# A change to a kernel

A Trainium2 kernel in Tile. Each change is traced through the code before it is run; then its result is given, and at the end why.

## The inputs

From the reference program:

~~~python
D_MODEL = 1024
BATCH = 1
SEQ = 256
DEPTH = 2
GRID_W = 64
CTX_LEN = 256
NORM_EPS = 1e-6
D_FF = 4 * D_MODEL
N_MOD = 6
SSD_HEADDIM = 64
SSD_HEADS = 16
SSD_INNER = SSD_HEADS * SSD_HEADDIM
SSD_GROUPS = 4
SSD_STATE = 128
SSD_CHUNK = 128
SSD_XBC = SSD_INNER + 2 * SSD_GROUPS * SSD_STATE
CONV_K = 3
GLA_HEADS = 8
GLA_DK = 64
GLA_DV = 128
GLA_KEY = GLA_HEADS * GLA_DK
GLA_VAL = GLA_HEADS * GLA_DV
GLA_GATE_RANK = 16
GLA_GATE_NORM = 16.0
HGRN_HEADS = 8
HGRN_DK = 128
HGRN_DV = 128
HGRN_WIDTH = HGRN_HEADS * HGRN_DV
S5_GROUP = 16
S5_GROUPS = 24
S5_WIDTH = S5_GROUPS * S5_GROUP
S5_STATE = 64
LIN_CHUNK = 64
EVEN_SPLITS = (SSD_INNER, SSD_XBC, 2 * SSD_HEADS, GLA_KEY, GLA_KEY, GLA_VAL, 2 * GLA_GATE_RANK, GLA_VAL)
ODD_SPLITS = (HGRN_WIDTH, HGRN_WIDTH, 2 * HGRN_WIDTH, HGRN_WIDTH, S5_WIDTH)
EVEN_IN = sum(EVEN_SPLITS)
ODD_IN = sum(ODD_SPLITS)
EVEN_MIX = SSD_INNER + GLA_VAL
ODD_MIX = HGRN_WIDTH + S5_WIDTH
kernel_name = 'hybrid_ssd_gla_hgrn2_s5_dit'
~~~

The reference program's inputs, by name, type and shape:

~~~text
x: float32 [1, 256, 1024]
c: float32 [1, 1024]
ctx: float32 [1, 256, 1024]
c_ctx: float32 [1024]
ada_w: float32 [2, 1024, 6144]
ada_b: float32 [2, 6144]
norm1_w: float32 [2, 1024]
norm2_w: float32 [2, 1024]
ssd_gla_w_in: float32 [1, 1024, 6208]
ssd_conv_w: float32 [1, 3, 3, 2048]
ssd_conv_b: float32 [1, 2048]
ssd_dt_bias: float32 [1, 2, 16]
ssd_a_log: float32 [1, 2, 16]
ssd_d: float32 [1, 16]
ssd_norm_w: float32 [1, 1024]
gla_gate_w: float32 [1, 2, 16, 512]
gla_gate_b: float32 [1, 2, 512]
gla_norm_w: float32 [1, 128]
ssd_gla_w_out: float32 [1, 2048, 1024]
hgrn_s5_w_in: float32 [1, 1024, 5504]
hgrn_lb_logits: float32 [2, 2, 1024]
hgrn_norm_w: float32 [1, 128]
s5_a_re: float32 [1, 2, 24, 64]
s5_a_im: float32 [1, 2, 24, 64]
s5_log_dt: float32 [1, 2, 24]
s5_b_re: float32 [1, 24, 64, 16]
s5_b_im: float32 [1, 24, 64, 16]
s5_c_re: float32 [1, 24, 16, 64]
s5_c_im: float32 [1, 24, 16, 64]
s5_d: float32 [1, 384]
s5_glu_w: float32 [1, 384, 384]
s5_glu_b: float32 [1, 384]
hgrn_s5_w_out: float32 [1, 1408, 1024]
mlp_w1: float32 [2, 1024, 4096]
mlp_w2: float32 [2, 4096, 1024]
final_norm_w: float32 [1024]
~~~

## The kernel

This version passes the check below. Parts that the changes do not touch are left out, as marked.

~~~python
import math
from contextlib import ExitStack
import numpy as np
import concourse.bass as bass
import concourse.tile as tile
from concourse import mybir
F32 = mybir.dt.float32
F32R = mybir.dt.float32r
I32 = mybir.dt.int32
AF = mybir.ActivationFunctionType
ALU = mybir.AluOpType
MUL, ADD, SUB, MIN, MAX = ALU.mult, ALU.add, ALU.subtract, ALU.min, ALU.max
PSUM = bass.MemoryType.PSUM
P = 128
T = 512
DM = 1024
EPS = 1e-6
RAW, HL = 4, 4
PD, PQ = 4, 4
QB, HB = 3, 12
EB, UB = 2, 2
S5R = 3
CB = 4
NALT = 100
NID = 8
DTM = 11
NF = 2
HACT = 2
ZN = 3, 1, 2, 2
ADN = 0, 6, 11, 0
WA = 0, 1
QP = -2, 1, 2, 5
VP = -2, -1, 0, -1
GP = -1, 0, 4, 6
SP = -2, -1, 1, 3, 3, 5
def emit(tc, A, out):
    nc = tc.nc
    V, S, G, PE, Q = nc.vector, nc.scalar, nc.gpsimd, nc.tensor, nc.sync
    top = ExitStack()
    def pool(name, bufs=1, side=None, stack=top, space=None):
        kw = dict(name=name, bufs=bufs, reuse_waits="tile")
        if side:
            kw["side"] = side
        if space is not None:
            kw["space"] = space
        return stack.enter_context(tc.tile_pool(**kw))
    cp = pool("const")
    hp = pool("acts")
    wp = pool("weights")
    pd = pool("psd", bufs=PD, space=PSUM)
    pq = pool("pss", bufs=PQ, space=PSUM)
    def tl(p, shape, tag, dt=F32, bufs=None):
        kw = dict(tag=tag, name=tag)
        if bufs is not None:
            kw["bufs"] = bufs
        return p.tile(list(shape), dt, **kw)
    def ps_d():
        return tl(pd, [P, T], "psd")
    def ps_s():
        return tl(pq, [P, T], "pss")
    def act(out_, in_, func, scale=1.0, bias=0.0):
        S.activation(out=out_, in_=in_, func=func, scale=scale, bias=bias)
    def tt(eng, o, a, b, op):
        eng.tensor_tensor(out=o, in0=a, in1=b, op=op)
    def ts(eng, o, a, s1, op0, s2=None, op1=None):
        if op1 is None:
            eng.tensor_scalar(out=o, in0=a, scalar1=s1, scalar2=None, op0=op0)
        else:
            eng.tensor_scalar(out=o, in0=a, scalar1=s1, scalar2=s2, op0=op0, op1=op1)
    def stt(eng, o, a, s, b, op0, op1):
        eng.scalar_tensor_tensor(out=o, in0=a, scalar=s, in1=b, op0=op0, op1=op1)
    def mm(o, l, r, start=True, stop=True):
        PE.matmul(o, lhsT=l, rhs=r, start=start, stop=stop, skip_group_check=True)
    def mm3(o, l, r, start, stop):
        mm(o, l[0], r[0], start, False)
        mm(o, l[0], r[1], False, False)
        mm(o, l[1], r[0], False, stop)
    def tr(o, i, rows=P):
        PE.transpose(o, i, ident[:rows, :rows])
# ... lines 80 to 85 left out
    def asel(o, i, op, fill, base=0, cm=-1, pat=1):
        G.affine_select(out=o, in_=i, pattern=[[pat, P]], compare_op=op, fill=fill, base=base,
                        channel_multiplier=cm)
# ... lines 89 to 96 left out
    def cumsum(o, x, d):
        n = x.shape[0]
        o, x = (t_ if d == 0 else t_[:, ::-1] for t_ in (o, x))
        V.tensor_tensor_scan(out=o, data0=rz[:n], data1=x, initial=0.0, op0=MUL, op1=ADD)
    def rows(ap, pat, **kw):
        return ap.rearrange(pat, **kw)
# ... lines 103 to 116 left out
    def row(dst, ap):
        G.dma_start(out=dst, in_=ap)
# ... lines 119 to 143 left out
    def small_t(src, dst, n):
        ps = ps_s()
        tr(ps[:, :n], src[:n], n)
        V.tensor_copy(dst[:, :n], ps[:, :n])
    def sigmoid_(buf):
        act(buf, buf, AF.Exp, scale=-1.0)
        act(buf, buf, AF.Ln, bias=1.0)
        act(buf, buf, AF.Exp, scale=-1.0)
# ... lines 152 to 158 left out
    def conv_w(tap, m):
        r = tap * 16 + m
        return vC[:, r:r + 1] if r < P else vB[:, 64 + r - P:65 + r - P]
    lo_eng = [V]
    lo_n = [0]
    def wtile(W, k0, kt, c0, n):
        raw = tl(wp, [P, kt, n], "wraw", bufs=RAW)
        Q.dma_start(out=raw, in_=W[k0 * P:(k0 + kt) * P, c0:c0 + n].rearrange("(k p) c -> p k c", p=P))
        return wsplit(raw, kt, n)
    def wsplit(raw, kt, n):
        hi = tl(wp, [P, kt, n], "whi", F32R, bufs=HL)
        lo = tl(wp, [P, kt, n], "wlo", F32R, bufs=HL)
        act(hi, raw, AF.Copy)
        eng = lo_eng[lo_n[0] % len(lo_eng)]
        lo_n[0] += 1
        tt(eng, lo, raw, hi, SUB)
        return hi, lo
    def ada_steps(l, g3, scratch):
        ps = ps_s()
        for k in range(8):
            for hf in range(2):
                raw = tl(wp, [P, 1024], "wraw", bufs=RAW)
                c0 = g3 * 2048 + 1024 * hf
                Q.dma_start(out=raw, in_=A["ada_w"][l, k * P:(k + 1) * P, c0:c0 + 1024])
                for g in range(2):
                    gg = 2 * hf + g
                    PE.matmul(ps[32 * gg:32 * gg + 32], lhsT=cs[:, k], rhs=raw[:, g * T:(g + 1) * T],
                              start=(k == 0), stop=(k == 7), skip_group_check=True,
                              tile_position=(0, 32 * gg))
            yield
        sb = scratch()
        act(sb, ps, AF.Copy)
        yield
        p2 = ps_s()
        for b in range(4):
            tr(p2[:, b * P:(b + 1) * P], sb[:, b * P:(b + 1) * P])
        src = p2.rearrange("p (b g r) -> p g b r", b=4, r=32)[:, :, :, 0:2]
        bias = vA[:, l * 48 + g3 * 16:l * 48 + g3 * 16 + 16].rearrange("p (g b) -> p g b", g=4)
        dst = mod[l][:, g3 * 16:g3 * 16 + 16].rearrange("p (g b) s -> p g b s", g=4)
# ... lines 198 to 200 left out
    def ada_all(scratch, *lg):
        for l, g3 in lg:
            yield from ada_steps(l, g3, scratch)
    def step(it, n=1):
        for _ in range(n):
            next(it, None)
    def drain(it):
        for _ in it:
            pass
    def mod_scale(o, l, which, ks):
        j = 8 if which == 1 else 32
        w = vA[:, 96 + 16 * (which - 1) + 8 * l:104 + 16 * (which - 1) + 8 * l]
        for s in range(2):
            stt(V, o[:, ks, s], mod[l][:, j:j + 8, s][:, ks], 1.0, w[:, ks], ADD, MUL)
    HALF = {1: slice(0, 256), 0: slice(256, 512)}
    def norm(pl, src, l, which, t0=0):
# ... lines 217 to 220 left out
        sh = mod[l][:, 0:8] if which == 1 else mod[l][:, 24:32]
        cut = lambda s: slice(HALF[s].start - t0, HALF[s].stop - t0)
        def stats(s, eng=None):
            ssq = ps_s()
            for k in range(8):
                sq = tl(pl, [P, 256], "nsa" if eng and k == 0 else "nsq", bufs=2)
                act(sq, src(k, cut(s)), AF.Square)
                if eng is None:
                    mm(ssq[:, :256], ones, sq, k == 0, k == 7)
                elif k == 0:
                    acc = sq
                else:
                    tt(eng, acc, acc, sq, ADD)
            if eng:
                mm(ssq[:, :256], ones, acc)
            r = rstd[s] = tl(pl, [P, 256], f"nrs{s}")
            act(r, ssq[:, :256], AF.Ln, scale=1.0 / DM, bias=eps)
            act(r, r, AF.Exp, scale=-0.5)
        def apply(s, ks=slice(0, 8)):
            if ks.start not in have:
                have.add(ks.start)
                mod_scale(scl, l, which, ks)
            a = cut(s)
            for k in range(ks.start, ks.stop):
                xh = tl(pl, [P, 256], "nxh", bufs=3)
                tt(V, xh, src(k, a), rstd[s], MUL)
                sc_, sh_ = scl[:, k, s:s + 1], sh[:, k, s:s + 1]
                act(hi[:, k, a], xh, AF.Identity, scale=sc_, bias=sh_)
                if k % NALT == 0:
                    act(xh, xh, AF.Identity, scale=sc_, bias=sh_)
                else:
                    ts(V, xh, xh, sc_, MUL, sh_, ADD)
                tt(V, lo[:, k, a], xh, hi[:, k, a], SUB)
        return (hi, lo), stats, apply
    def gemm_f(ps, w, xs, first=True, last=True):
        n_ = len(xs)
        for k, x in enumerate(xs):
            mm3(ps, (w[0][:, k], w[1][:, k]), x, first and k == 0, last and k == n_ - 1)
    def by_halves(jobs, mid=None):
        pss = [ps_d() for _ in jobs]
        for s in (1, 0):
            for ps, (w, xs, put) in zip(pss, jobs):
                gemm_f(ps[:, HALF[s]], w, xs(HALF[s]))
                put(s, ps)
            if s == 1 and mid:
                mid()
    def ktiles(x, a=slice(None)):
        return [(x[0][:, k, a], x[1][:, k, a]) for k in range(x[0].shape[1])]
    def gemm_t(W, c0, x, toks, put):
        w = [wtile(W, 4 * i, 4, c0, 256) for i in range(2)]
        for i, pair in enumerate(toks):
            ps = ps_d()
            for j, tok in enumerate(pair):
                t_ = slice(tok * P, (tok + 1) * P)
                for k in range(8):
                    wk = w[k // 4]
                    mm3(ps[:, 256 * j:256 * j + 256], (x[0][:, k, t_], x[1][:, k, t_]),
                        (wk[0][:, k % 4], wk[1][:, k % 4]), k == 0, k == 7)
            put(i, ps)
    xd = tc.dram_tile([8, P, T], F32, name="xd")
    xd2 = tc.dram_tile([8, P, 256], F32, name="xd2")
    acd = tc.dram_tile([2, 16, T], F32, name="acd")
    w1d = tc.dram_tile([2, 2, P, 12, P], F32, name="w1d")
    cld = tc.dram_tile([2, 2, P, 12, P], F32, name="cld")
    kcd = tc.dram_tile([384, 240], F32, name="kcd")
    phd = tc.dram_tile([3, P, 24, 64], F32, name="phd")
    def s5_setup(stack, side, eng):
        pl = pool("s5p", stack=stack, side=side)
        qb = ExitStack()
        plb = pool("s5ph", stack=qb, side=side)
        n_ = [0]
        def sm(shape=(P, 24)):
            n_[0] += 1
            return tl(pl, list(shape), f"v{n_[0]}")
        pr = sm((P, P))
        V.memset(pr, 0.0)
        S.dma_start(out=pr[0:24], in_=A["s5_a_re"][0].rearrange("d (a t) p -> (d a) (t p)", t=2))
        S.dma_start(out=pr[24:48], in_=A["s5_a_im"][0].rearrange("d (a t) p -> (d a) (t p)", t=2))
        ld = sm((24, 2, 1))
        S.dma_start(out=ld[:, :, 0], in_=A["s5_log_dt"][0].rearrange("d (a t) -> (d a) t", t=2))
        lr = sm((24, 2, 64))
        V.tensor_copy(lr, ld.to_broadcast([24, 2, 64]))
        bs = [sm((P, 12, 16)) for _ in range(2)]
        crow = [[sm((96, 2, 64)) for _ in range(2)] for _ in range(2)]
        for i, n_k in enumerate(("re", "im")):
            src = A["s5_b_" + n_k][0].rearrange("(a t) p c -> t p a c", t=2)
            for t2 in range(2):
                S.dma_start(out=bs[i][64 * t2:64 * t2 + 64], in_=src[t2])
            src = A["s5_c_" + n_k][0].rearrange("(a t) c p -> a c t p", t=2)
            for a in range(12):
                S.dma_start(out=crow[i][a // 6][16 * (a % 6):16 * (a % 6) + 16], in_=src[a])
        yield
        ps = ps_s()
# ... lines 314 to 317 left out
        are, aim, ldt = pv[:, 0:24], pv[:, 24:48], pv[:, 48:72]
        MAGIC = 12582912.0
        def rnd(o, x, c):
            ts(V, o, x, c, MUL)
            ts(V, o, o, MAGIC, ADD)
            ts(V, o, o, -MAGIC, ADD)
        def split(c, bits, n):
            r, parts = c, []
            for _ in range(n - 1):
                e_ = math.floor(math.log2(abs(r))) - bits + 1
                q_ = math.floor(r / 2.0 ** e_) * 2.0 ** e_
                parts.append(q_)
                r -= q_
            return parts + [r]
        def minus_k(r, k, parts):
            for c in parts:
                stt(V, r, k, -c, r, MUL, ADD)
        def vexp(o, x):
            k, r, q_ = sm(), sm(), sm()
            ki = tl(pl, [P, 24], f"vi{n_[0]}", I32)
            V.tensor_copy(r, x)
            ts(V, r, r, -87.0, MAX, 88.0, MIN)
            rnd(k, r, 1.0 / math.log(2.0))
            minus_k(r, k, split(math.log(2.0), 12, 3))
            ts(V, q_, r, 1.0 / 5040.0, MUL)
            for c in (720.0, 120.0, 24.0, 6.0, 2.0, 1.0):
                stt(V, q_, q_, 1.0 / c, r, ADD, MUL)
            ts(V, q_, q_, 1.0, ADD)
            ts(V, k, k, 127.0, ADD, 8388608.0, MUL)
            V.tensor_copy(ki, k)
            tt(V, o, q_, ki.bitcast(F32), MUL)
        delta, mag, x, cth, sth = sm(), sm(), sm(), sm(), sm()
        vexp(delta, ldt)
# ... lines 351 to 355 left out
        for mult in (4096.0, 1.0):
            rnd(k, x, 1.0 / (two_pi * mult))
            minus_k(x, k, [p_ * mult for p_ in split(two_pi, 11, 4)])
        ts(V, x, x, -math.pi, MAX, math.pi, MIN)
        ts(V, x, x, 0.5, MUL)
        tt(V, y2, x, x, MUL)
        f_ = math.factorial
        ts(V, s_, y2, 1.0 / f_(13), MUL)
        for n in (11, 9, 7, 5, 3):
            stt(V, s_, s_, (-1.0) ** ((n - 1) // 2) / f_(n), y2, ADD, MUL)
        stt(V, s_, s_, 1.0, x, ADD, MUL)
        ts(V, c_, y2, -1.0 / f_(14), MUL)
        for n in (12, 10, 8, 6, 4, 2):
            stt(V, c_, c_, (-1.0) ** (n // 2) / f_(n), y2, ADD, MUL)
        ts(V, c_, c_, 1.0, ADD)
        stt(V, sth, s_, 2.0, c_, MUL, MUL)
# ... lines 372 to 379 left out
        den, m1_, zr, zi, t_ = sm(), sm(), sm(), sm(), sm()
# ... lines 381 to 383 left out
        V.reciprocal(out=den, in_=den)
# ... lines 385 to 394 left out
        def cmul(orr, oi, ar, ai, br, bi, shape, nbi=None, eng=eng):
            n_e = int(np.prod(shape))
            names = " ".join(f"x{i}" for i in range(len(shape)))
            dims = {f"x{i}": v_ for i, v_ in enumerate(shape)}
            a_, b_ = (tl(plc, [P, 768], n)[:, :n_e].rearrange(f"p ({names}) -> p {names}", **dims) for n in ("cma", "cmb"))
            tt(eng, a_, ar, br, MUL)
            tt(eng, b_, ai, bi, MUL)
            tt(eng, orr, a_, b_, SUB)
            tt(eng, a_, ar, bi if nbi is None else nbi, MUL)
            tt(eng, b_, ai, br, MUL)
            tt(eng, oi, a_, b_, ADD if nbi is None else SUB)
        def pwr(i, j, n):
            cmul(pw[0][:, :, i + 1:i + 1 + n], pw[1][:, :, i + 1:i + 1 + n],
                 pw[0][:, :, 1:1 + n], pw[1][:, :, 1:1 + n],
                 pw[0][:, :, j:j + 1].to_broadcast([P, 24, n]), pw[1][:, :, j:j + 1].to_broadcast([P, 24, n]),
                 (24, n))
# ... lines 411 to 445 left out
        BB = [tl(pl, [P, 24, 16], f"BB{i}") for i in range(2)]
# ... lines 447 to 451 left out
        for _ in range(NID):
# ... lines 453 to 466 left out
        for d in range(2):
# ... lines 468 to 477 left out
            for a0 in range(0, 12, 4):
                sl = slice(a0, a0 + 4)
                Wt = [tl(pl, [P, 4, 8, 16], f"wt{i}") for i in range(2)]
                CL = [tl(pl, [P, 4, 9, 16], f"cl{i}") for i in range(2)]
# ... lines 482 to 511 left out
        G.dma_start(out=kcd.rearrange("(a p) x -> p a x", p=P), in_=kc.rearrange("p a j c -> p a (j c)"))
    def s5_run(pl, h, dst):
# ... lines 514 to 516 left out
        def put_u(f):
            def put(s, ps):
                a = HALF[s]
                if s == 0:
                    act(usb[:, f], ps[:, a], AF.Copy)
                V.tensor_copy(uj[:, f, :, a.start // 8:a.stop // 8], ps[:, a].rearrange("p (m j) -> p j m", j=8))
            return put
        by_halves([(wtile(W1i, 0, 8, 5120 + P * f, P), lambda a: ktiles(h, a), put_u(f)) for f in range(3)])
        ud = tc.dram_tile([384, 8, 64], F32, name="ud")
        U = tl(pl, [P, 24, 64], "U")
        S.dma_start(out=ud.rearrange("(a p) j m -> p a j m", p=P), in_=uj)
# ... lines 528 to 586 left out
        pss = [ps_s() for _ in range(2)]
        for t2 in range(2):
            TT = ring()
# ... lines 590 to 596 left out
        for d in range(2):
            for i in range(2):
                CL = ring()
# ... lines 600 to 620 left out
        S.dma_start(out=yj, in_=yd.rearrange("(a p) j m -> p a j m", p=P))
# ... lines 622 to 629 left out
        c0 = 2.0 * math.sqrt(2.0 / math.pi)
# ... lines 631 to 635 left out
        S.dma_start(out=gwt, in_=A["s5_glu_w"][0].rearrange("(k p) c -> p k c", p=P))
# ... lines 637 to 649 left out
        ps = ps_s()
# ... lines 651 to 656 left out
    W0 = A["ssd_gla_w_in"][0]
    W1i = A["hgrn_s5_w_in"][0]
# ... lines 659 to 662 left out
        ps = ps_s()
# ... lines 664 to 675 left out
        p2 = ps_s()
# ... lines 677 to 700 left out
    xtm = tl(xp, [P, 4, DM], "xtm")
    lay = ExitStack()
    l0 = pool("l0", stack=lay)
    vtm = tl(l0, [P, 4, DM], "vtm")
    sr = tl(l0, [P, 4, DM], "sr")
# ... lines 706 to 711 left out
    def dt_proj():
        raw = tl(wp, [P, 8, P], "wraw", bufs=RAW)
        V.memset(raw, 0.0)
        for i, c0 in enumerate((3072, 3088, 5152, 5168)):
            Q.dma_start(out=raw[:, :, 32 * i:32 * i + 16], in_=W0[:, c0:c0 + 16].rearrange("(k p) c -> p k c", p=P))
        w = wsplit(raw, 8, P)
        ps = ps_d()
        gemm_f(ps, w, ktiles(h))
        act(dlr, ps, AF.Copy)
# ... lines 721 to 749 left out
        sg = src
# ... lines 751 to 789 left out
        S.dma_start(out=acd[d], in_=ac[32 * d:32 * d + 16])
    dtm, acm, wts, eac, etot = (tl(s1, [P, 4, 64], n) for n in ("dtm", "acm", "wts", "eac", "etot"))
    ddt = tl(s1, [P, 4, 16], "ddt")
    ps = ps_s()
# ... lines 794 to 798 left out
    ps = ps_s()
# ... lines 800 to 816 left out
    def bcol(t, c, lo_, n, w):
        return t[:, c, lo_:lo_ + n].unsqueeze(2).to_broadcast([P, n, w])
    def state(d, c, prev):
        xw = tl(s2, [P, DM], "xw", bufs=1)
        tt(G, xw.rearrange("p (h d) -> p h d", h=16), xtm[:, c].rearrange("p (h d) -> p h d", h=16),
           bcol(wts, c, 32 * d, 16, 64), MUL)
        o = tl(s2, [P, DM], f"H{d}", bufs=2)
        for hf in range(2):
            ps = ps_s()
            for g in range(2):
                gg = 2 * hf + g
                mm(ps[:, 256 * g:256 * g + 256], btm[:, c, gg * P:(gg + 1) * P], xw[:, gg * 256:gg * 256 + 256])
            oh = o[:, hf * T:(hf + 1) * T]
            if prev is None:
                act(oh, ps, AF.Copy)
            else:
                tt(V, oh.rearrange("p (h d) -> p h d", h=8),
                   prev[:, hf * T:(hf + 1) * T].rearrange("p (h d) -> p h d", h=8),
                   bcol(etot, c, 32 * d + 8 * hf, 8, 64), MUL)
                tt(V, oh, oh, ps, ADD)
        return o
    def scan_out(c, hs):
# ... lines 839 to 841 left out
        Ssb = tl(s2, [P, 4, P], "Ssb", bufs=1)
        act(Ssb, S_ps.rearrange("p (g i) -> p g i", g=4), AF.Copy)
        sdt = tl(s2, [P, 4, P], "y", bufs=2)
        tt(G, sdt, Ssb, ident.unsqueeze(1).to_broadcast([P, 4, P]), MUL)
        sd = tl(s2, [P, 4, 1], "sd")
        V.tensor_reduce(out=sd, in_=sdt, axis=mybir.AxisListType.X, op=ADD)
# ... lines 848 to 851 left out
        for hf in range(2):
            yI = ps_s()
            for g in (2 * hf, 2 * hf + 1):
                R = []
# ... lines 856 to 858 left out
                X = tl(s2, [P, 4, P], "X")
                W_ = tl(s2, [P, 4, P], "W")
# ... lines 861 to 870 left out
                        act(X[:, h_], R[1][:, h_], AF.Identity, bias=nac[:, c, col:col + 1])
                    else:
                        ts(V, X[:, h_], R[1][:, h_], acm[:, c, 32 + col:33 + col], SUB)
                    stt(V, X[:, h_], R[0][:, h_], acm[:, c, col:col + 1], X[:, h_], SUB, MIN)
                act(X, X, AF.Exp)
                tt(V, X, X, W_, MUL)
                for h_ in range(4):
                    hh = 4 * g + h_
                    o_ = (g % 2) * 256 + h_ * 64
                    for q_ in (0, 64):
                        PE.matmul(yI[q_:q_ + 64, o_:o_ + 64], lhsT=X[:, h_, q_:q_ + 64], rhs=xtm[:, c, hh * 64:hh * 64 + 64], start=True, stop=True, skip_group_check=True, tile_position=(0, q_))
                yield
            xs = xtm[:, c, hf * T:(hf + 1) * T]
            xs3 = xs.rearrange("p (h d) -> p h d", h=8)
            tt(G, xs3, xs3, dsk[:, 8 * hf:8 * hf + 8].unsqueeze(2).to_broadcast([P, 8, 64]), MUL)
            tt(V, xs, xs, yI, ADD)
            for d in range(2):
                if hs[d] is None:
                    continue
                yX = ps_s()
                for g in range(2):
                    gg = 2 * hf + g
                    mm(yX[:, 256 * g:256 * g + 256], cT[:, gg, c * P:(c + 1) * P], hs[d][:, gg * 256:gg * 256 + 256])
                t1 = tl(s2, [P, T], "y", bufs=2)
                tt(V, t1.rearrange("p (h d) -> p h d", h=8), yX.rearrange("p (h d) -> p h d", h=8),
                   bcol(eac, c, 32 * d + 8 * hf, 8, 64), MUL)
                tt(G, xs, xs, t1, ADD)
    def silu_ps(pl, ps, tag, bufs):
        sg = tl(pl, [P, T], tag, bufs=bufs)
        ts(V, sg, ps, -44.0, MAX)
        sigmoid_(sg)
        tt(V, sg, sg, ps, MUL)
        return sg
    PAIRS = ((0, 1), (2, 3))
    def two(t):
        return t.rearrange("p (t c) -> p t c", t=2)
    scr = [lambda: tl(s2, [P, T], "y", bufs=2)]
    adn = [0]
    def counted(it):
        for _ in it:
            adn[0] += 1
            yield
    ad = counted(ada_all(lambda: scr[0](), (0, 1), (0, 2)))
    def v_r_proj():
        for ch in range(4):
            def put(i, ps, ch=ch):
                act(vtm[:, 2 * i:2 * i + 2, 256 * ch:256 * ch + 256], two(ps), AF.Copy)
            gemm_t(W0, 4128 + 256 * ch, h, PAIRS, put)
            yield
        for ch in range(4):
            def put(i, ps, ch=ch):
                sg = sr[:, 2 * i:2 * i + 2, 256 * ch:256 * ch + 256]
                ts(V, sg, two(ps), -44.0, MAX)
                sigmoid_(sg)
                tt(V, sg, sg, two(ps), MUL)
            gemm_t(W0, 5184 + 256 * ch, h, PAIRS, put)
            yield
    fill = v_r_proj()
    f1 = state(0, 0, None)
    b1 = state(1, 1, None)
    step(fill)
    def run_out(c, hs):
        for i, _ in enumerate(scan_out(c, hs)):
            if i % 2 == 1:
                step(fill)
    f2 = state(0, 1, f1)
    b2 = state(1, 0, b1)
    run_out(0, (None, b1))
    run_out(1, (f1, None))
    f3 = state(0, 2, f2)
    b3 = state(1, 3, b2)
    run_out(2, (f2, b3))
    run_out(3, (f3, b2))
    vr = fill
    s2s.close()
    ssd.close()
    def both(gens):
        out_, live = [None, None], [0, 1]
        while live:
            for d in list(live):
                try:
                    next(gens[d])
                except StopIteration as e_:
                    out_[d] = e_.value
                    live.remove(d)
        return out_
    def lin_elem(pl, d, gc, q_, k_, kscal, esc, o0, nm):
        no = 4 - o0
        n = no * P
        cumsum(gc, gc, d)
        yield
        g3 = gc.rearrange("p (c t) -> p c t", t=P)
        last, mid = (P - 1, 63) if d == 0 else (0, 64)
        v3 = lambda t, m=no: t[:, :m * P].rearrange("p (c t) -> p c t", t=P)
        ke = tl(pl, [P, T], "ke", bufs=EB)
        ns = 3 if d == 0 else 4
# ... lines 967 to 980 left out
        act(kt, gm, AF.Exp, scale=-esc)
        tt(V, qt, q_, qt, MUL)
        yield
        el, em = (tl(pl, [P, 4, 1], n_, bufs=2) for n_ in ("el", "em"))
        act(el, g3[:, :, last:last + 1], AF.Exp, scale=esc)
        act(em, g3[:, :, mid:mid + 1], AF.Exp, scale=esc)
        ps = ps_s()
        for i, c in enumerate((0, 1, 2) if d == 0 else (0, 1, 3)):
            tr(ps[:, i * P:(i + 1) * P], ke[:, c * P:(c + 1) * P])
        kd = tl(pl, [P, 384], nm + "kd", bufs=UB)
        act(kd, ps[:, :384], AF.Copy)
        yield
        kl = k_[:, o0 * P:]
# ... lines 994 to 999 left out
    def lin_states(pl, d, kd, el, em, vsl, nh, o0, nm):
# ... lines 1001 to 1003 left out
        for i in range(3):
            c, nx = seq[i], seq[i + 1]
            ps = ps_s()[:, i * P:(i + 1) * P]
            at = min(c, 2) * P
            for hh in range(nh):
                mm(ps[hh * dk:(hh + 1) * dk], kd[:, at + hh * dk:at + (hh + 1) * dk], vsl(c, hh))
            s_ = tl(pl, [P, P], "su", bufs=3)
            if prev is None:
                act(s_, ps, AF.Copy)
            else:
                stt(V, s_, prev, el[:, c], ps, MUL, ADD)
            prev = s_
            if nx >= o0:
                sts[nx] = tl(pl, [P, P], f"{nm}st{nx}", bufs=UB)
                act(sts[nx], s_, AF.Copy, scale=em[:, nx])
            yield
        return sts
    def att_pair(att, d, slots):
        for i, (r, kt, qt, c0) in enumerate(slots):
            o = i * P
            A_, B_ = slice(c0, c0 + 64), slice(c0 + 64, c0 + P)
            if d == 0:
                mm(att[0:64, o:o + P], kt[r, A_], qt[r, c0:c0 + P])
                mm(att[64:P, o + 64:o + P], kt[r, B_], qt[r, B_])
            else:
                mm(att[0:64, o:o + 64], kt[r, A_], qt[r, A_])
                mm(att[64:P, o:o + P], kt[r, B_], qt[r, c0:c0 + P])
    def masked(pm, d, att, n):
        a3 = att[:, :n * P].rearrange("p (s i) -> p s i", s=n)
        m = (mf if d == 0 else mb).bitcast(I32).unsqueeze(1)
        if d == 0:
            V.copy_predicated(pm[0:64], m[0:64].to_broadcast([64, n, P]), a3[0:64])
            V.copy_predicated(pm[64:P, :, 64:P], m[64:P, :, 64:P].to_broadcast([64, n, 64]), a3[64:P, :, 64:P])
        else:
            V.copy_predicated(pm[0:64, :, 0:64], m[0:64, :, 0:64].to_broadcast([64, n, 64]), a3[0:64, :, 0:64])
            V.copy_predicated(pm[64:P], m[64:P].to_broadcast([64, n, P]), a3[64:P])
    def new_masks(pl, n):
        pm = [tl(pl, [P, n, P], f"pm{d}") for d in range(2)]
        for d in range(2):
            G.memset(pm[d], 0.0)
        return pm
    def lin_out(pl, pm, units, o_dst):
        n = len(units)
        if n == 2:
            a_ = ps_s()
            att = [a_[:, d * 256:] for d in range(2)]
        else:
            att = [ps_s(), ps_s()]
        for d in range(2):
            att_pair(att[d], d, [u_[d] for u_ in units])
        for d in range(2):
            masked(pm[d], d, att[d], n)
        pa = tl(pl, [P, n, P], "pa", bufs=2)
        tt(G, pa, pm[0], pm[1], ADD)
        o = ps_s()
        for i, u_ in enumerate(units):
            os_ = o[:, i * P:(i + 1) * P]
            inter = [x_ for x_ in u_[3:] if x_ is not None]
            for j, (qd_, s_) in enumerate(inter):
                mm(os_, qd_, s_, j == 0, False)
            mm(os_, pa[:, i], u_[2], not inter, True)
        o_dst(o)
    def rstd_small(t_, n):
        act(t_, t_, AF.Ln, scale=1.0 / n, bias=eps)
        act(t_, t_, AF.Exp, scale=-0.5)
    gla = ExitStack()
    g1 = pool("gla", stack=gla)
    g2 = pool("gla2", bufs=1, stack=gla)
    gw = tl(g1, [P, T], "gw")
    for d in range(2):
        S.dma_start(out=gw[64 + 32 * d:80 + 32 * d], in_=A["gla_gate_w"][0, d])
    pmask = new_masks(g1, 4)
    ssq = tl(g1, [P, 4, 4], "ssqz")
    osq = tl(g1, [P, 4, 8], "osq")
    def z_proj():
        for g in range(4):
            def put(i, ps, g=g):
                sg = silu_ps(g2, ps, "sg", 1)
                ys = xtm[:, 2 * i:2 * i + 2, 256 * g:256 * g + 256]
                tt(G, ys, ys, two(sg), MUL)
                for j in range(2):
                    S.activation(out=sg[:, 256 * j:256 * j + 256], in_=ys[:, j], func=AF.Square,
                                 accum_out=ssq[:, 2 * i + j, g:g + 1])
            gemm_t(W0, 256 * g, h, PAIRS, put)
            yield
        rstd_small(ssq, 256)
        for c in range(4):
            y3 = xtm[:, c].rearrange("p (g f) -> p g f", g=4)
            tt(V, y3, y3, ssq[:, c].unsqueeze(2).to_broadcast([P, 4, 256]), MUL)
        yield
    def vr_z():
        yield from vr
        yield from z_proj()
    fill = vr_z()
    def gla_w(t_):
        return [wtile(W0, 0, 8, c0 + P * t_, P) for c0 in (3104, 3616)]
    def gla_in(t_, ws):
        qk = []
        for w, sc in zip(ws, (0.125, 1.0)):
            ps = ps_d()
            gemm_f(ps, w, ktiles(h))
            d_ = tl(g2, [P, T], "gq" if sc != 1.0 else "gk", bufs=QB)
            act(d_, ps, AF.Copy, scale=sc)
            qk.append(d_)
        def chain(d):
            ps = ps_s()
            b0 = 64 + 32 * d
            mm(ps, gw[b0:b0 + 16, t_ * P:(t_ + 1) * P], dlr[b0:b0 + 16])
            gb = vB[:, 24 + 4 * d + t_:25 + 4 * d + t_]
            e1 = tl(g2, [P, T], "ge1", bufs=2)
            act(e1, ps, AF.Abs, bias=gb)
            yield
            act(e1, e1, AF.Exp, scale=-1.0)
            yield
            act(e1, e1, AF.Ln, bias=1.0)
            lg = tl(g2, [P, T], "gc", bufs=2)
            ts(V, lg, ps, gb, ADD, 0.0, MIN)
            yield
            tt(V, lg, lg, e1, SUB)
            yield
            nm = f"g{d}"
            qt, kt, kd, el, em = yield from lin_elem(g2, d, lg, qk[0], qk[1], None, 1.0 / 16.0, 0, nm)
            sts = yield from lin_states(g2, d, kd, el, em, lambda c, hh: vtm[:, c, (2 * t_ + hh) * P:(2 * t_ + hh + 1) * P],
                                        2, 0, nm)
            return qt, kt, sts
        return both([chain(d) for d in range(2)])
    def gla_out(t_, el_):
        for hh in range(2):
            units = []
            r = slice(64 * hh, 64 * hh + 64)
            hd_ = 2 * t_ + hh
            hs_ = slice(hd_ * P, (hd_ + 1) * P)
            for c in range(4):
                cs_ = slice(c * P, (c + 1) * P)
                un = [(r, el_[0][1], el_[0][0], c * P), (r, el_[1][1], el_[1][0], c * P), vtm[:, c, hs_]]
                for d in range(2):
                    s_ = el_[d][2].get(c)
                    un.append(None if s_ is None else (el_[d][0][r, cs_], s_[r]))
                units.append(un)
            def put(o, hs_=hs_, hd_=hd_):
                o3 = o.rearrange("p (c f) -> p c f", c=4)
                ov = vtm[:, :, hs_]
                act(ov, o3, AF.Copy)
                sq = tl(g2, [P, 4, P], "pa", bufs=2)
                tt(G, sq, ov, ov, MUL)
                tt(G, ov, ov, sr[:, :, hs_], MUL)
                V.tensor_reduce(out=osq[:, :, hd_:hd_ + 1], in_=sq, axis=mybir.AxisListType.X, op=ADD)
                rstd_small(osq[:, :, hd_:hd_ + 1], 128)
                tt(V, ov, ov, osq[:, :, hd_:hd_ + 1].to_broadcast([P, 4, P]), MUL)
            lin_out(g2, pmask, units, put)
    scr[0] = lambda: tl(g2, [P, T], "ge1", bufs=2)
    lo_eng[:] = [V, V, G]
    cur = gla_in(0, gla_w(0))
    wn = gla_w(1)
    for t_ in range(4):
        step(fill, ZN[t_])
        nxt = gla_in(t_ + 1, wn) if t_ < 3 else None
        wn = gla_w(t_ + 2) if t_ < 2 else None
        step(ad, ADN[t_])
        if t_ == 3:
            drain(fill)
            step(ad, max(0, 10 - adn[0]))
        gla_out(t_, cur)
        cur = nxt
    gla.close()
    lo_eng[:] = [V]
    WO = A["ssd_gla_w_out"][0]
    mgs = ExitStack()
    mg = pool("mixg", stack=mgs, side="right")
    scr[0] = lambda: tl(mg, [P, T], "adasb")
    for part, src in enumerate((xtm, vtm)):
        if part == 0:
            mx = [tl(hp, [P, 8, T], n, F32R) for n in ("hhi", "hlo")]
        else:
            mx = [tl(mg, [P, 8, T], n, F32R) for n in ("mgh", "mgl")]
        for f in range(8):
# ... lines 1180 to 1182 left out
            nw = vB[:, 16 + f:17 + f] if part == 0 else vB[:, 96:97]
            act(mx[0][:, f], ps, AF.Copy, scale=nw)
            stt(V, mx[1][:, f], ps, nw, mx[0][:, f], MUL, SUB)
        if part == 0:
            xT = tl(xp, [P, 8, T], "xtm")
            S.dma_start(out=xT, in_=xd.rearrange("k p t -> p k t"))
        def add_out(m):
            def put(s, ps):
                a = HALF[s]
                stt(V, xT[:, m, a], ps[:, a], mod[0][:, 16 + m, s:s + 1], xT[:, m, a], MUL, ADD)
            return put
# ... lines 1194 to 1212 left out
    def relu2(pl, ps, n, sq_eng):
        r = tl(pl, [P, T], "mr", bufs=2)[:, :n]
        act(r, ps, AF.Relu)
        tt(sq_eng, r, r, r, MUL)
        hi, lo = (tl(pl, [P, n], t, F32R, bufs=HB) for t in ("hidh", "hidl"))
        act(hi, r, AF.Copy)
        tt(V, lo, r, hi, SUB)
        return hi, lo
    def mlp(pl, l, h, x, extra, mid):
        W1, W2 = A["mlp_w1"][l], A["mlp_w2"][l]
        hid = {}
        def up(k):
            w = wtile(W1, 0, 8, k * P, P)
            ps = ps_d()
            gemm_f(ps, w, ktiles(h))
            hid[k] = relu2(pl, ps, T, V)
            step(extra)
        def add_out(m):
            def put(s, ps):
                a = HALF[s]
                stt(V, x[:, m, a], ps[:, a], mod[l][:, 40 + m, s:s + 1], x[:, m, a], MUL, ADD)
            return put
        def keep(k):
            def put(s, ps):
                if s == 0:
                    hid[k] = relu2(pl, ps, T, V)
            return put
        by_halves([(wtile(W1, 0, 8, k * P, P), lambda a: ktiles(h, a), keep(k)) for k in range(4)])
        for k in range(4, 8):
            up(k)
        for q in range(4):
            hq = lambda a: [(hid[k][0][:, a], hid[k][1][:, a]) for k in range(8 * q, 8 * q + 8)]
            for k in range(8 * q + 8, min(8 * q + 12, 32)):
                up(k)
            for m in range(4 if q == 3 else 8):
                w = wtile(W2, 8 * q, 8, m * P, P)
                ps = ps_d()
                gemm_f(ps, w, hq(slice(0, T)))
                for s in (1, 0):
                    add_out(m)(s, ps)
                step(extra)
            for k in range(8 * q + 12, min(8 * q + 16, 32)):
                up(k)
        drain(extra)
        by_halves([(wtile(W2, 24, 8, m * P, P), hq, add_out(m)) for m in range(4, 8)], mid)
    ml = ExitStack()
    mp = pool("mlp", stack=ml)
    s5s = ExitStack()
    s5i = s5_setup(s5s, "right", G)
    def background():
        ad = ada_all(lambda: tl(mp, [P, T], "mr", bufs=2), (1, 0), (1, 1), (1, 2))
        for i in range(30):
            step(s5i)
            yield
            step(ad)
            yield
        for _ in s5i:
            yield
        s5s.close()
    np_ = ExitStack()
    def next_norm():
        n1 = pool("norm", stack=np_)
        r = norm(n1, lambda k, a: xT[:, k, a], 1, 1)
        nn.extend(r)
        r[1](1, G)
        r[2](1)
# ... lines 1279 to 1285 left out
    S.dma_start(out=xd2.rearrange("k p t -> p k t"), in_=xT[:, :, 256:])
    lx.close()
    lay = ExitStack()
    l1 = pool("l1", stack=lay)
    hl = (h[0][:, :, 256:], h[1][:, :, 256:])
    ym = [tl(l1, [P, 3, 256], n, F32R) for n in ("ymh", "yml")]
    vtm = tl(l1, [P, 4, DM], "vtm")
    qs = tl(l1, [P, 8, 256], "qs")
    sgl = tl(l1, [P, 2, DM], "sgl")
    sx = ExitStack()
    s5 = s5_run(pool("s5run", stack=sx, side="right"), h, ym)
    lo_eng[:] = [V]
    step(s5)
    hg = ExitStack()
    h1 = pool("hgrn", stack=hg)
    lg_ = vB[:, 32:64].rearrange("p (l r) -> p l r", l=2)
    lbm, lbs, lb, omlb = (tl(h1, [P, 16], n) for n in ("lbm", "lbs", "lb", "omlb"))
    lbe = tl(h1, [P, 2, 16], "lbe")
    tt(V, lbm, lg_[:, 0], lg_[:, 1], MAX)
    for l in range(2):
        tt(V, lbe[:, l], lg_[:, l], lbm, SUB)
    act(lbe, lbe, AF.Exp)
    tt(V, lbs, lbe[:, 0], lbe[:, 1], ADD)
    V.reciprocal(out=lbs, in_=lbs)
    for l in range(2):
        tt(V, lbe[:, l], lbe[:, l], lbs, MUL)
    tt(V, lb, lbe[:, 0], lbe[:, 1], ADD)
    tt(V, lb, lb, lbe[:, 0], SUB)
    ts(V, omlb, lb, -1.0, MUL, 1.0, ADD)
    osq = tl(h1, [P, 2, 8], "osq1")
    def q_proj(ch):
        ps = ps_d()
        for mi in range(2):
            w = wtile(W1i, 0, 8, 256 * ch + P * mi, P)
            gemm_f(ps[:, 256 * mi:256 * mi + 256], w, ktiles(hl))
        q_ = qs[:, 2 * ch:2 * ch + 2]
        ts(V, q_, two(ps), -44.0, MAX)
        sigmoid_(q_)
        tt(V, q_, q_, two(ps), MUL)
    def v_proj(ch):
        def put(i, ps):
            act(vtm[:, 2 * i:2 * i + 2, 256 * ch:256 * ch + 256], two(ps), AF.Copy)
        gemm_t(W1i, 1024 + 256 * ch, h, PAIRS, put)
    def g_proj(ch):
        def put(i, ps):
            g_ = sgl[:, :, 256 * ch:256 * ch + 256]
            ts(V, g_, two(ps), -44.0, MAX)
            sigmoid_(g_)
            tt(V, g_, g_, two(ps), MUL)
        gemm_t(W1i, 4096 + 256 * ch, h, ((2, 3),), put)
    def hgrn_in(hd_):
        def chain(d):
            r = 8 * d + hd_
            w = wtile(W1i, 0, 8, 2048 + P * r, P)
            ps = ps_d()
            gemm_f(ps, w, ktiles(h))
            E = tl(h2, [P, T], "hE", bufs=2)
            act(E, ps, AF.Exp, scale=-1.0)
            yield
            ts(V, E, E, 1.8e19, MIN)
            L = tl(h2, [P, T], "hL", bufs=2)
            yield
            act(L, E, AF.Ln, bias=1.0)
            yield
            act(L, L, AF.Exp, scale=-1.0)
            yield
            tt(V, E, E, L, MUL)
            act(L, L, AF.Ln, scale=omlb[:, r:r + 1], bias=lb[:, r:r + 1])
            yield
            nm = f"h{d}"
            qt, kt, kd, el, em = yield from lin_elem(h2, d, L, qs[:, hd_], E, omlb[:, r:r + 1], 1.0, 2, nm)
            hs_ = slice(hd_ * P, (hd_ + 1) * P)
            sts = yield from lin_states(h2, d, kd, el, em, lambda c, _: vtm[:, c, hs_], 1, 2, nm)
            return qt, kt, sts
        return both([chain(d) for d in range(2)])
    def hgrn_out(hd_, res):
        units = []
        hs_ = slice(hd_ * P, (hd_ + 1) * P)
        r = slice(0, P)
        f_, b_ = res
        for c in (2, 3):
            cs_ = slice((c - 2) * P, (c - 1) * P)
            units.append([(r, f_[1], f_[0], (c - 2) * P), (r, b_[1], b_[0], (c - 2) * P), vtm[:, c, hs_],
                          (f_[0][:, cs_], f_[2][c]), (b_[0][:, cs_], b_[2][c])])
        def put(o):
            sq = tl(h2, [P, 2, P], "pa", bufs=2)
            for c in range(2):
                S.activation(out=sq[:, c], in_=o[:, c * P:(c + 1) * P], func=AF.Square,
                             accum_out=osq[:, c, hd_:hd_ + 1])
            rstd_small(osq[:, :, hd_:hd_ + 1], 128)
            for c in range(2):
                stt(V, vtm[:, 2 + c, hs_], o[:, c * P:(c + 1) * P], osq[:, c, hd_:hd_ + 1], sgl[:, c, hs_], MUL, MUL)
        lin_out(h2, pmask, units, put)
    def projs(slot):
        for f_, at in ((q_proj, QP), (v_proj, VP), (g_proj, GP)):
            for ch in range(4):
                if at[ch] == slot:
                    f_(ch)
        for a_ in SP:
            if a_ == slot:
                step(s5)
    projs(-2)
    projs(-1)
    h2 = pool("hgrn2", bufs=1, stack=hg)
    pmask = new_masks(h2, 2)
    lo_eng[:] = [V, V, G]
    def y_out(b):
        w = wtile(WO, 8, 3, 256 * b, 256)
        for i in range(2):
            gemm_f(po[b][:, HALF[1 - i]], [w_[:, :, i * P:(i + 1) * P] for w_ in w], ktiles(ym), i == 0, False)
    cur = hgrn_in(0)
    WO = A["hgrn_s5_w_out"][0]
    for hd_ in range(8):
        projs(hd_)
        nxt = hgrn_in(hd_ + 1) if hd_ < 7 else None
        if hd_ == 7:
            drain(s5)
            po = [ps_d() for _ in range(4)]
            for b in range(4):
                y_out(b)
        hgrn_out(hd_, cur)
        cur = nxt
    hg.close()
    sx.close()
    lo_eng[:] = [V]
    xL = tl(pool("xl", side="right"), [P, 8, 256], "xL")
    S.dma_start(out=xL, in_=xd2.rearrange("k p t -> p k t"))
    mx = [tl(hp, [P, 8, T], n, F32R).rearrange("p k t -> p (k t)")[:, :8 * 256].rearrange("p (k t) -> p k t", t=256)
          for n in ("hhi", "hlo")]
    def head_out(f):
        ps = ps_s()
        for c in range(2):
            tr(ps[:, c * P:(c + 1) * P], vtm[:, 2 + c, f * P:(f + 1) * P])
        act(mx[0][:, f], ps[:, :256], AF.Copy, scale=vB[:, 97:98])
        stt(V, mx[1][:, f], ps[:, :256], vB[:, 97:98], mx[0][:, f], MUL, SUB)
    kx = ktiles(mx)
    for f in range(6):
        head_out(f)
    for m in range(8):
        w = wtile(WO, 0, 6, m * P, P)
        gemm_f(po[m // 2][:, HALF[1 - m % 2]], w, kx[:6], False, False)
    for f in range(6, 8):
        head_out(f)
    for b in range(2):
        w = wtile(WO, 6, 2, 512 * b, 512)
        for i in range(4):
            m = 4 * b + i
# ... lines 1433 to 1437 left out
    n1 = pool("norm", stack=np_)
    h, stats, apply = norm(n1, lambda k, a: xL[:, k, a], 1, 2, 256)
    stats(0)
    apply(0)
# ... lines 1442 to 1445 left out
    G.dma_start(out=fw, in_=A["final_norm_w"].partition_broadcast(P))
    W1, W2 = A["mlp_w1"][1], A["mlp_w2"][1]
    hh_, hl_ = (tl(mp, [P, 32, 256], n, F32R) for n in ("hh1", "hl1"))
    for k in range(32):
        w = wtile(W1, 0, 8, k * P, P)
        ps = ps_d()[:, :256]
        gemm_f(ps, w, ktiles(h, slice(0, 256)))
        r = tl(mp, [P, 256], "mr", bufs=2)
        act(r, ps, AF.Relu)
        tt(G, r, r, r, MUL)
        act(hh_[:, k], r, AF.Copy)
        tt(V, hl_[:, k], r, hh_[:, k], SUB)
    ssq = ps_s()
    xo = tl(mp, [P, 2, DM], "xo")
    acc = tl(mp, [P, 256], "acc")
    hk = ktiles((hh_, hl_))
    for m in range(8):
        ps = ps_d()[:, :256]
        for kq in range(4):
            w = wtile(W2, 8 * kq, 8, m * P, P)
            gemm_f(ps, w, hk[8 * kq:8 * kq + 8], kq == 0, kq == 3)
        stt(V, xL[:, m], ps, mod[1][:, 40 + m, 0:1], xL[:, m], MUL, ADD)
        sq = acc if m == 0 else tl(mp, [P, 256], "mr", bufs=2)
        act(sq, xL[:, m], AF.Square)
        p2 = ps_s()
        if m > 6:
            for c in range(2):
                for i, s_ in enumerate((acc, sq)):
                    mm(ssq[:, c:c + 1], s_[:, c * P:(c + 1) * P], ones[:, 0:1], i == 0, i == 1)
        elif m:
            tt(G, acc, acc, sq, ADD)
        for c in range(2):
            tr(p2[:, c * P:(c + 1) * P], xL[:, m, c * P:(c + 1) * P])
        ms_ = slice(m * P, (m + 1) * P)
        tt(V, xo[:, :, ms_], p2[:, :256].rearrange("p (c f) -> p c f", c=2),
           fw[:, ms_].unsqueeze(1).to_broadcast([P, 2, P]), MUL)
    rs = tl(mp, [P, 2], "rs")
# ... lines 1483 to 1485 left out
    for hf in range(2):
# ... lines 1487 to 1493 left out
_INS = ['x', 'c', 'ctx', 'c_ctx', 'ada_w', 'ada_b', 'norm1_w', 'norm2_w', 'ssd_gla_w_in', 'ssd_conv_w', 'ssd_conv_b',
# ... lines 1495 to 1497 left out
def kernel(**inputs):
# ... lines 1499 to 1502 left out
    for name in _INS:
        a = np.ascontiguousarray(inputs[name])
        arrays[f"in_{name}_dram"] = a
        A[name] = nc.dram_tensor(f"in_{name}_dram", a.shape, mybir.dt.from_np(a.dtype), kind="ExternalInput").ap()
    out = nc.dram_tensor("out_0_dram", (1, 256, DM), F32, kind="ExternalOutput").ap()
# ... lines 1508 to 1512 left out
~~~

## The check

Each version is built for the chip and then run in the instruction-level simulator with its race detector on. The run must end, and the outputs must be finite and agree with the reference within bounds. A version can fail by a data race, a semaphore race, a deadlock, NaN or inf, wrong values, a read of memory that it has not written, or a refusal by the build. The simulator fills memory that was never written with NaN and refuses most reads of bytes that still belong to an earlier tile. Tile gives a tile its slot at its first write; tiles of one tag take their slots in the order in which the code first writes them, while other ready work may be reordered; a deadlock over slots is found when the kernel is built.

## Change 1, to the kernel above

~~~diff
--- before.py
+++ after.py
@@ -30,8 +30,8 @@
 ADN = 0, 6, 11, 0
 WA = 0, 1
 QP = -2, 1, 2, 5
-VP = -2, -1, 0, -1
-GP = -1, 0, 4, 6
+VP = -2, -1, -1, 0
+GP = -1, 0, 3, 4
 SP = -2, -1, 1, 3, 3, 5
 def emit(tc, A, out):
     nc = tc.nc
@@ -267,16 +267,18 @@
     def ktiles(x, a=slice(None)):
         return [(x[0][:, k, a], x[1][:, k, a]) for k in range(x[0].shape[1])]
     def gemm_t(W, c0, x, toks, put):
-        w = [wtile(W, 4 * i, 4, c0, 256) for i in range(2)]
-        for i, pair in enumerate(toks):
-            ps = ps_d()
-            for j, tok in enumerate(pair):
+        pss = [ps_d() for _ in toks]
+        for hf in range(2):
+            w = [wtile(W, 4 * hf + 2 * i, 2, c0, T) for i in range(2)]
+            for i, tok in enumerate(toks):
                 t_ = slice(tok * P, (tok + 1) * P)
-                for k in range(8):
-                    wk = w[k // 4]
-                    mm3(ps[:, 256 * j:256 * j + 256], (x[0][:, k, t_], x[1][:, k, t_]),
-                        (wk[0][:, k % 4], wk[1][:, k % 4]), k == 0, k == 7)
-            put(i, ps)
+                for k in range(4):
+                    kk = 4 * hf + k
+                    mm3(pss[i], (x[0][:, kk, t_], x[1][:, kk, t_]),
+                        (w[k // 2][0][:, k % 2], w[k // 2][1][:, k % 2]), kk == 0, kk == 7)
+                if hf == 1:
+                    put(i, pss[i])
+            yield
     xd = tc.dram_tile([8, P, T], F32, name="xd")
     xd2 = tc.dram_tile([8, P, 256], F32, name="xd2")
     acd = tc.dram_tile([2, 16, T], F32, name="acd")
@@ -901,9 +903,7 @@
         sigmoid_(sg)
         tt(V, sg, sg, ps, MUL)
         return sg
-    PAIRS = ((0, 1), (2, 3))
-    def two(t):
-        return t.rearrange("p (t c) -> p t c", t=2)
+    ALL = (0, 1, 2, 3)
     scr = [lambda: tl(s2, [P, T], "y", bufs=2)]
     adn = [0]
     def counted(it):
@@ -912,19 +912,16 @@
             yield
     ad = counted(ada_all(lambda: scr[0](), (0, 1), (0, 2)))
     def v_r_proj():
-        for ch in range(4):
+        for ch in range(2):
+            c5 = slice(T * ch, T * ch + T)
+            yield from gemm_t(W0, 4128 + T * ch, h, ALL, lambda i, ps: act(vtm[:, i, c5], ps, AF.Copy))
+        for ch in range(2):
             def put(i, ps, ch=ch):
-                act(vtm[:, 2 * i:2 * i + 2, 256 * ch:256 * ch + 256], two(ps), AF.Copy)
-            gemm_t(W0, 4128 + 256 * ch, h, PAIRS, put)
-            yield
-        for ch in range(4):
-            def put(i, ps, ch=ch):
-                sg = sr[:, 2 * i:2 * i + 2, 256 * ch:256 * ch + 256]
-                ts(V, sg, two(ps), -44.0, MAX)
+                sg = sr[:, i, T * ch:T * ch + T]
+                ts(V, sg, ps, -44.0, MAX)
                 sigmoid_(sg)
-                tt(V, sg, sg, two(ps), MUL)
-            gemm_t(W0, 5184 + 256 * ch, h, PAIRS, put)
-            yield
+                tt(V, sg, sg, ps, MUL)
+            yield from gemm_t(W0, 5184 + T * ch, h, ALL, put)
     fill = v_r_proj()
     f1 = state(0, 0, None)
     b1 = state(1, 1, None)
@@ -1076,16 +1073,15 @@
     ssq = tl(g1, [P, 4, 4], "ssqz")
     osq = tl(g1, [P, 4, 8], "osq")
     def z_proj():
-        for g in range(4):
-            def put(i, ps, g=g):
+        for ch in range(2):
+            def put(i, ps, ch=ch):
                 sg = silu_ps(g2, ps, "sg", 1)
-                ys = xtm[:, 2 * i:2 * i + 2, 256 * g:256 * g + 256]
-                tt(G, ys, ys, two(sg), MUL)
+                ys = xtm[:, i, T * ch:T * ch + T]
+                tt(G, ys, ys, sg, MUL)
                 for j in range(2):
-                    S.activation(out=sg[:, 256 * j:256 * j + 256], in_=ys[:, j], func=AF.Square,
-                                 accum_out=ssq[:, 2 * i + j, g:g + 1])
-            gemm_t(W0, 256 * g, h, PAIRS, put)
-            yield
+                    S.activation(out=sg[:, 256 * j:256 * j + 256], in_=ys[:, 256 * j:256 * j + 256], func=AF.Square,
+                                 accum_out=ssq[:, i, 2 * ch + j:2 * ch + j + 1])
+            yield from gemm_t(W0, T * ch, h, ALL, put)
         rstd_small(ssq, 256)
         for c in range(4):
             y3 = xtm[:, c].rearrange("p (g f) -> p g f", g=4)
@@ -1319,20 +1315,22 @@
             w = wtile(W1i, 0, 8, 256 * ch + P * mi, P)
             gemm_f(ps[:, 256 * mi:256 * mi + 256], w, ktiles(hl))
         q_ = qs[:, 2 * ch:2 * ch + 2]
-        ts(V, q_, two(ps), -44.0, MAX)
+        p2 = ps.rearrange("p (t c) -> p t c", t=2)
+        ts(V, q_, p2, -44.0, MAX)
         sigmoid_(q_)
-        tt(V, q_, q_, two(ps), MUL)
-    def v_proj(ch):
-        def put(i, ps):
-            act(vtm[:, 2 * i:2 * i + 2, 256 * ch:256 * ch + 256], two(ps), AF.Copy)
-        gemm_t(W1i, 1024 + 256 * ch, h, PAIRS, put)
-    def g_proj(ch):
-        def put(i, ps):
-            g_ = sgl[:, :, 256 * ch:256 * ch + 256]
-            ts(V, g_, two(ps), -44.0, MAX)
-            sigmoid_(g_)
-            tt(V, g_, g_, two(ps), MUL)
-        gemm_t(W1i, 4096 + 256 * ch, h, ((2, 3),), put)
+        tt(V, q_, q_, p2, MUL)
+    def v_proj():
+        for ch in range(2):
+            c5 = slice(T * ch, T * ch + T)
+            yield from gemm_t(W1i, 1024 + T * ch, h, ALL, lambda i, ps: act(vtm[:, i, c5], ps, AF.Copy))
+    def g_proj():
+        for ch in range(2):
+            def put(i, ps, ch=ch):
+                g_ = sgl[:, i, T * ch:T * ch + T]
+                ts(V, g_, ps, -44.0, MAX)
+                sigmoid_(g_)
+                tt(V, g_, g_, ps, MUL)
+            yield from gemm_t(W1i, 4096 + T * ch, h, (2, 3), put)
     def hgrn_in(hd_):
         def chain(d):
             r = 8 * d + hd_
@@ -1376,11 +1374,13 @@
             for c in range(2):
                 stt(V, vtm[:, 2 + c, hs_], o[:, c * P:(c + 1) * P], osq[:, c, hd_:hd_ + 1], sgl[:, c, hs_], MUL, MUL)
         lin_out(h2, pmask, units, put)
+    vg = v_proj(), g_proj()
     def projs(slot):
-        for f_, at in ((q_proj, QP), (v_proj, VP), (g_proj, GP)):
-            for ch in range(4):
-                if at[ch] == slot:
-                    f_(ch)
+        for ch in range(4):
+            if QP[ch] == slot:
+                q_proj(ch)
+        for it, at in zip(vg, (VP, GP)):
+            step(it, at.count(slot))
         for a_ in SP:
             if a_ == slot:
                 step(s5)
~~~

### Trace

1. The diff, hunk by hunk.
 - Constants: `VP` and `GP` become step slots for two generators. `ZN`, `PD`, `RAW`, `HL` stay.
 - `gemm_t`: becomes a generator. It names one psd tile per token block up front, runs K in two halves of two `wtile`s each (`[P, 2, 512]`, tags wraw, whi, wlo), yields after each half, and calls `put` in the second half.
 - `PAIRS`/`two` removed, `ALL` added.
 - `v_r_proj`, `z_proj`: two column blocks of 512, with `yield from gemm_t`. They write vtm, sr, xtm and ssq.
 - `q_proj`: a local `p2` view replaces `two(ps)`.
 - `v_proj`, `g_proj`: become generators over vtm and sgl.
 - `projs`: steps the generators `at.count(slot)` times.

2. Indices and shapes of `gemm_t`. For hf = 0, `W` row blocks are 4*0+0 = 0 and 2, two k-tiles each, so kk runs 0..3; for hf = 1 they are 4 and 6, kk 4..7. `w[k // 2][..][:, k % 2]` matches. Start falls on kk = 0 only and stop on kk = 7. Output is 512 fp32 columns, exactly one 2 KiB bank, within the limit of one bank per matmul that the Trainium skill's PSUM page sets. Each token block now has its own bank, so no other group's `first_mm` can clear its bits. A weight tile is 2*512*4 = 4096 bytes against 4*256*4 = 4096 before, so slot size does not change.

3. The put functions. V and R columns: 4128 + 512*ch and 5184 + 512*ch cover the same 1024 columns as four blocks of 256. In `z_proj`, ssq index `2 * ch + j` runs 0..3, and `ys[:, 256 * j:256 * j + 256]` is group 2*ch + j of block i, as `ssq[:, 2*i+j, g]` was before. `G` touches xtm and sg, both SBUF, so no PSUM operand reaches GpSimd. The lambda reads `c5` late, but `yield from` finishes the block before `c5` changes. `g_proj` with toks (2, 3) enumerates i = 0, 1, matching sgl's two blocks. No wrong index here.

4. Yield counts. `v_r_proj` yields 4 blocks * 2 = 8 times, as before. `step(fill)` is called once after `b1`, then `run_out` steps on i = 1 and 3. `scan_out` prints one `yield` per g, so four yields and two steps per call; four calls give 8, in total 9 steps. The generator is therefore exhausted before `vr = fill`. Parts of `scan_out` are left out; extra yields there could only make it finish earlier. `state` uses `ps_s`, and the printed lines of `scan_out` use `ps_s` as well, so the four psd banks held between halves meet no printed competitor in this phase. This stage closes on its printed lines.

5. The GLA phase, with psd tiles held across a yield. `fill = vr_z()`; `yield from vr` gives nothing, so z yields come first: yield 1 = ch 0 half 0, yield 2 = ch 0 half 1, yield 3 = ch 1 half 0, yield 4 = ch 1 half 1. `ZN = 3, 1, 2, 2`, and `step(fill, ZN[t_])` at t_ = 0 makes three steps. It stops after ch 1 half 0, with four psd tiles written on kk 0..3 and unread. `PD, PQ = 4, 4`: every psd slot is taken, and each is freed only by `put` of half 1.
 Next in the code is `nxt = gla_in(t_ + 1, wn)`, which does `ps = ps_d()` twice. These tiles need a slot at their first write, so they wait for ch 1 half 1. Half 1 comes in the code only at t_ = 1, `step(fill, ZN[1])`.
 Can the scheduler simply pull half 1 forward? Different tags may interleave, so this depends on what half 1 needs: two weight tiles.

6. The weight slots for that half, by order of first write of whi (`HL` = 4, likewise wlo):
 - `gla_w(0)`: 2 tiles, read by `gla_in(0)`, freed.
 - `wn = gla_w(1)`: 2 tiles, read by `gla_in(1)`.
 - z ch 0 half 0, ch 0 half 1, ch 1 half 0: 2 tiles each, all freed by their own matmuls.
 - `wn = gla_w(t_ + 2)` at t_ = 0, that is `gla_w(2)`: 2 tiles, read by `gla_in(2)` at t_ = 1.
 - z ch 1 half 1: 2 tiles.
 When z ch 1 half 1 wants its first whi slot, `gla_w(1)` holds 2 and `gla_w(2)` holds 2: all four. `gla_w(2)` is freed by `gla_in(2)`, which needs psd tiles that come after those of `gla_in(1)`. `gla_w(1)` is freed by `gemm_f(ps, w, ktiles(h))` in `gla_in(1)`, which waits for a psd slot. That slot waits for z ch 1 half 1, which waits for a whi slot. The circle is closed.

7. Can another order break it? Tiles of one tag get slots in code order, so half 1's whi cannot overtake `gla_w(2)`; even if the scheduler delays other work, `gla_w(1)` stays held since its only readers need psd. The psd tiles of z ch 1 half 0 likewise precede those of `gla_in(1)`. `wsplit` allocates both hi and lo with `bufs=HL`, so wlo gives the same count. In the version before, `gemm_t` ran whole between yields, so no psd tile outlived a step and the circle had no psd edge.

8. The HGRN phase, checked for the same form. `VP = -2, -1, -1, 0`: slot -2 runs V ch 0 half 0; slot -1 runs ch 0 half 1 and ch 1 half 0, leaving four psd tiles held. `GP = -1, ...` then starts G ch 0 half 0 with two more psd tiles and two whi tiles. `cur = hgrn_in(0)` adds two more weight tiles and two psd tiles, and only `projs(0)` makes V ch 1 half 1. Four whi tiles (G 2, `hgrn_in(0)` 2) wait on psd, and psd waits on two whi tiles behind them: a second circle of the same kind. `s5_run` is partly left out and is not needed for it.

9. Remaining places. `q_proj`'s `p2` is the same view as `two(ps)`. Removed names `PAIRS` and `two` have no printed use left: z, v, g and q are all converted. Each new consumer keeps tile accesses that Tile orders, so no unordered access appears in the printed lines.

10. Weighing. Arithmetic, shapes and engines hold. The slot circle of step 6 involves only printed lines and constants (`PD` 4, `HL` 4, `ZN[0]` 3), exists on every schedule that keeps order within a tag, and is met while the kernel is built, before any value exists. The circle of step 8 would be a second one. The forecast is a deadlock over psd and weight slots.

Verdict before the run: it deadlocks (chance of passing: 3 in 100).

### Result

The version deadlocked.

~~~text
DeadlockException: Deadlock detected!
Tile xtm_4271 (needed by I-4272, InstDMACopy from kernel.py::1184) is waiting for a slot of tag 'xtm' (without tag= or offset=, a tile's tag is its name) of pool 'x' (bufs=1); all of that tag's slots are held by xtm_533.
Tile psd_3127 (needed by I-3128, InstMatmult from kernel.py::73) is waiting for a slot of tag 'psd' (without tag= or offset=, a tile's tag is its name) of pool 'psd' (bufs=4); all of that tag's slots are held by psd_3063, psd_3064, psd_3065, psd_3066.
Tile whi_3387 (needed by I-3389, InstActivation from kernel.py::62) is waiting for a slot of tag 'whi' (without tag= or offset=, a tile's tag is its name) of pool 'weights' (bufs=4); all of that tag's slots are held by whi_2893, whi_2899, whi_3289, whi_3295.
Tile wraw_3654 (needed by I-3655, InstDMACopy from kernel.py::182) is waiting for a slot of tag 'wraw' (without tag= or offset=, a tile's tag is its name) of pool 'weights' (bufs=4); all of that tag's slots are held by wraw_3385, wraw_3391, wraw_3641, wraw_3647.
If the tiles on a line above must be live at the same time, raise bufs= for their tag or give some of them another tag.
  line 1508, in kernel: with tile.TileContext(nc, schedule_with_timeline_sim=True) as tc:
~~~

## Trying a fix

Steps 5 to 7 found it: psd_3063 to psd_3066 are the four z banks that `ZN[0]` = 3 leaves open, and whi_3387 is their second half's weight, behind whi_2893, whi_2899, whi_3289 and whi_3295. Every stop must fall after a second half; step 8's `VP` and `GP` break that too.

~~~diff
--- before.py
+++ after.py
@@ -27,10 +27,10 @@
 NF = 2
 HACT = 2
-ZN = 3, 1, 2, 2
+ZN = 2, 2, 2, 2
 ADN = 0, 6, 11, 0
 WA = 0, 1
 QP = -2, 1, 2, 5
-VP = -2, -1, -1, 0
-GP = -1, 0, 3, 4
+VP = -2, -2, -1, -1
+GP = 0, 0, 4, 4
 SP = -2, -1, 1, 3, 3, 5
 def emit(tc, A, out):
~~~

Each stop in the GLA and HGRN phases now follows `put`, so no psd bank waits behind another phase's weights; inside a block the second half needs only two whi slots. V columns for heads 4 to 7 exist before `hgrn_in(4)`, and G blocks before `hgrn_out(0)` and `hgrn_out(4)`. Tile sizes and peak counts stay. The remaining risk is a fault in left-out lines or in the new weight traffic that the deadlock hid; it weighs little. Chance of passing: 86 in 100.

The patched version passed the check.

The pass confirms that, with the new slots, the GLA and HGRN phases build and give right values; the patched version was not run on a chip. It cures the fault and gives up only the stops between halves there. "Every stop must fall after a second half" is too strong: `step(fill)` in the V and R phase still stops after first halves. By the printed code, a `yield` only after the `hf` loop would mend `gemm_t` itself. No run tested the `VP` and `GP` lines alone.

## Why change 1 failed

The deciding rule, that tiles of one tag get slots in code order, comes from the stated check: the second half's weights cannot pass those of `gla_w(2)`. Before the change, `gemm_t` ran whole between yields, so every accumulation of `gemm_t` met its `put` within the step that opened it, and `ZN` could stop anywhere.

On a chip. The build stops while the instructions are being ordered, so no program exists and nothing reaches a chip.

The trace in hindsight. The forecast was right. Steps 5 and 6 decided it, and their counts hold: the message shows four psd and four whi holders. Step 7 says that the only readers of `gla_w(1)` need psd, but `tt(eng, lo, raw, hi, SUB)` in `wsplit` also reads `hi` and needs none; the matmuls still hold the slots, so the circle stands. Step 4 leaned on printed `scan_out` lines only; its count of 9 steps for 8 yields stands, and the reported stop lies in the later GLA phase. Step 8's second circle, V block 1 held while G takes 2 whi and `hgrn_in(0)` 2 more, was not run, since the build stopped earlier; left-out `s5_run` lines also fall in that stretch. The patched version lacks it, because `VP` and `GP` now give both halves of a block to one slot.

To carry over. When a Tile generator is given a `yield` between the first matmul of an accumulation and the last read of its PSUM tile, count the PSUM slots it leaves open. Then list, in code order, which tiles the interleaved work takes from every tag that the rest of the accumulation still needs, and whether that work can release them without one of those PSUM slots.
